# A change to a kernel

A Trainium2 kernel in raw Bass. Each change is traced through the code before it is run; then its result is given, and at the end why.

## The inputs

From the reference program:

~~~python
D_MODEL = 1024
BATCH = 1
SEQ = 256
DEPTH = 2
N_BRANCH = 4
HEAD_DIM = 64
BRANCH_WIDTH = D_MODEL // N_BRANCH
N_HEADS = BRANCH_WIDTH // HEAD_DIM
NORM_EPS = 1e-6
RW_DECAY_LORA = 64
RW_AAA_LORA = 64
RW_GATE_LORA = 128
RW_DECAY_SCALE = 0.606531
RW_LN_EPS = 64e-5
SB_BLOCK = 128
RET_CHUNK = 128
RET_GN_EPS = 1e-5
ROPE_BASE = 10000.0
CONV_WIDTH = 31
CONV_LN_EPS = 1e-5
D_FF = 2816
N_EXPERTS = 8
TOP_K = 2
D_FF_EXPERT = 1408
MOE_BLOCK = 256
RW_IN = 3 * BRANCH_WIDTH + RW_DECAY_LORA + RW_AAA_LORA + RW_GATE_LORA
SB_IN = 3 * BRANCH_WIDTH
RET_IN = 4 * BRANCH_WIDTH
CONV_IN = 2 * BRANCH_WIDTH
N_IN = RW_IN + SB_IN + RET_IN + CONV_IN
MIX_SPLITS = [RW_IN, RW_IN + SB_IN, RW_IN + SB_IN + RET_IN]
RW_SPLITS = [BRANCH_WIDTH, 2 * BRANCH_WIDTH, 3 * BRANCH_WIDTH,
             3 * BRANCH_WIDTH + RW_DECAY_LORA, 3 * BRANCH_WIDTH + RW_DECAY_LORA + RW_AAA_LORA]
N_A_LAYERS = DEPTH // 2
N_B_LAYERS = DEPTH - N_A_LAYERS
LRU_WIDTH = D_MODEL
LRU_HEADS = 8
def setup_inputs(seed=0):
    out = dict(first_inputs(seed))
    for name, value in second_inputs(seed + 1).items():
        if name != "x":
            out[name + "_2"] = value
    return out
def setup_inputs(seed=0):
    import zlib
    import numpy as np
    out = dict(_drawn_inputs(seed))
    spreads = {}
    factors = {'rw_k_k': 3.069,
     'rw_ln_b': 8.0,
     'conv_b': 4.878,
     'conv_ln_b': 8.0,
     'a_norm_2': 5.052,
     'a_gate_b_2': 8.0,
     'kv_norm_2': 8.0,
     'k_norm_2': 8.0,
     'cmp_pos_2': 28.139,
     'cmp_b1_2': 51.428,
     'cmp_b2_2': 37.368,
     'b_norm_2': 8.0,
     'b_gate_b_2': 64.0,
     'q_norm_2': 8.0,
     'f_norm_2': 3.169}
    for name, (base, spread) in spreads.items():
        noise = np.random.default_rng([zlib.crc32(name.encode()), seed]).standard_normal(out[name].shape)
        drawn = base * np.exp(spread * noise) if base else spread * noise
        out[name] = __import__('jax').numpy.asarray(drawn.astype(out[name].dtype))
    for name, factor in factors.items():
        out[name] = (out[name] * factor).astype(out[name].dtype)
    return out
~~~

## The kernel

This version passes the check below. Parts that the changes do not touch are left out, as marked.

~~~python
from contextlib import ExitStack
import numpy as np
import concourse.bass as bass
from concourse import mybir
F32 = mybir.dt.float32
F32R = mybir.dt.float32r
I32 = mybir.dt.int32
U32 = mybir.dt.uint32
ALU = mybir.AluOpType
ACT = mybir.ActivationFunctionType
AX = mybir.AxisListType.X
P = 128
T = 256
TT = T // P
D = 1024
KT = D // P
HD = 64
NH = 4
NHQ = 16
G = 4
# ... lines 21 to 33 left out
CB, CS = 32, 16
NC = (T - CB) // CS + 1
# ... lines 36 to 67 left out
        self.first, self.raw, self.cols, self.slot, self.high = {}, [], [], [], []
# ... lines 69 to 105 left out
    def at(self, name, i=0):
        return self.first[name] + i
# ... lines 108 to 115 left out
    place, at = {}, 0
# ... lines 117 to 120 left out
CONSTS, N_CONSTS = columns([
# ... lines 122 to 131 left out
PARAMS, N_PARAMS = columns(
# ... lines 133 to 137 left out
def constant_arrays():
    c = np.zeros((P, N_CONSTS), np.float32)
    def put(name, a):
        at, n = CONSTS[name]
# ... lines 142 to 157 left out
    swap = np.zeros((P, P), np.float32)
# ... lines 159 to 192 left out
    def put(name, v, rows=slice(0, P)):
        at, n = PARAMS[name]
# ... lines 195 to 232 left out
    units = []
# ... lines 234 to 265 left out
        for half in (BRANCH_ORDER[:2], BRANCH_ORDER[2:]):
# ... lines 267 to 299 left out
class Steps:
    def __init__(self, sem, *names):
        self.sem, self.names, self.count = sem, names, 0
    def at(self, name, rnd=0):
        return rnd * len(self.names) + self.names.index(name) + 1
    def mark(self, ins, name, rnd=0):
        self.count += 1
        assert self.count == self.at(name, rnd), (name, rnd, self.count)
        ins.then_inc(self.sem, 1)
        return self.count
class Chain:
    def __init__(self, eng, sem):
        self.eng, self.sem, self.count = eng, sem, 0
# ... lines 313 to 321 left out
    def run(self, ins, steps=None, name=None, rnd=0):
        if steps is None:
            self.count += 1
            ins.then_inc(self.sem, 1)
            self.eng.wait_ge(self.sem, self.count)
        else:
            self.eng.wait_ge(steps.sem, steps.mark(ins, name, rnd))
def build(nc, stream, consts_in, params_in, x_in, out):
    units = Units()
    assert units.count == stream.shape[0]
    with ExitStack() as ctx:
        def sb(name, shape, dt=F32):
            return ctx.enter_context(nc.sbuf_tensor(name, shape, dt))
        def sem(name):
            return ctx.enter_context(nc.semaphore(name))
# ... lines 337 to 345 left out
        consts = sb("consts", [P, N_CONSTS])
# ... lines 347 to 351 left out
        rows = nc.dram_tensor("normed_rows", (T, D), F32, kind="Internal").ap()
        top_index = sb("top_index", [P, TT, 8], U32)
        glu = sb("glu", [P, 2, T])
        with ExitStack() as shared:
            def split_operand(name, shape, dt=F32R):
                return shared.enter_context(nc.sbuf_tensor(name, shape, dt))
# ... lines 358 to 367 left out
        with ExitStack() as shared:
            queries_at = 18944
            shared.enter_context(nc.sbuf_tensor("up_to_queries", [P, queries_at], F32))
# ... lines 371 to 373 left out
        banks = ctx.enter_context(nc.psum_tensor("banks", [P, 8, 512], F32))
        def const(name, *index):
            at, n = CONSTS[name]
            return consts[:, at:at + n]
        def par(name, i=0, n=1, rows=slice(0, P)):
            at, _ = PARAMS[name]
            return params[rows, at + i:at + i + n]
        def w(at, *dims, rows=slice(0, P)):
            n = 1
            for d in dims:
                n *= d
            ap = work[rows, at:at + n]
            return ap if len(dims) == 1 else ap.rearrange(
                "p (a b) -> p a b" if len(dims) == 2 else "p (a b c) -> p a b c", **dict(zip("abc", dims)))
        def bank(b, n=1, rows=slice(0, P)):
            return banks[rows, b:b + n, :].rearrange("p a b -> p (a b)")
        def grid(ap, a):
            return ap.rearrange("p (a b) -> p a b", a=a)
        PAIR = 2 * T + 2 * P
        def diagonals(s):
            return grid(s[:, 0:2 * T], 2)[:, :, 0:P], grid(s[:, 2 * T:PAIR], 2)
        def matrix(h, c):
            return (h % 2) * 4 + 2 * c + h // 2
        def half(r):
            return slice(HD * r, HD * r + HD)
# ... lines 399 to 416 left out
        def q_scale_pair(i):
            return grid(q_scale, 2)[:, :, 8 * i:8 * i + 8]
        def branch_bank(n):
            return banks[:, 6 + n % 2 if n < 8 else (6, 7, 4, 5)[n % 4], :]
        def fill_bank(n):
            return banks[:, 6 + n % 2, :]
        flat_hidden = hidden[:, :, :].rearrange("p a b -> p (a b)")
        gathered = grid(flat_hidden[:, 0:KT * CAP], KT)
        sel = grid(flat_hidden[:, 1024:1024 + TT * CAP], TT)
        token_hidden = grid(flat_hidden[:, 1280:1280 + 4 * P], 2)
# ... lines 427 to 430 left out
        result_parts = (h_hi[:, 4:8, :].rearrange("p a b -> p (a b)"), h_lo[:, 4:8, :].rearrange("p a b -> p (a b)"))
        hidden_parts = (g_hi[:, :, :].rearrange("p a (b s) -> p (a b) s", b=2),
                        g_lo[:, :, :].rearrange("p a (b s) -> p (a b) s", b=2))
        chosen, slot, gate_of = (w(WORK - 96 + 32 * i, TT, 16) for i in range(3))
        KC, EXW, HIDN, KR, KD, VSW, QR, GA, KCM, VCM = 0, 2048, 3968, 4224, 6272, 8320, 9344, 11392, 11520, 11584
        HB, KSQ, QSQ = 12288, 14336, 16896
        Y_AT, Z_IN, R_AT, GI_AT, A_AT, XR_AT, TH_AT = 0, 2048, 8192, 10240, 12288, 18944, 20992
        Q_BANK = (6, 7, 4, 5)
        def q_means(i):
            return banks[:, i, 256:288]
        x_loaded = [sem(f"x_loaded{a}") for a in range(TT)]
        first_loaded, tables_loaded = sem("first_loaded"), sem("tables_loaded")
        landed = [sem(f"landed{i}") for i in range(RING_FIXED + RING_MORE)]
        unit_hi, unit_lo, unit_used = sem("unit_hi"), sem("unit_lo"), sem("unit_used")
        stored = sem("stored")
        v_chain, a_chain = sem("v_chain"), sem("a_chain")
        norm_squares, norm_offset, norm_root = sem("norm_squares"), sem("norm_offset"), sem("norm_root")
        NORM_V = Steps(sem("norm_vector"), "diagonal0", "diagonal1")
        NORM_P = Steps(sem("norm_products"), *[f"pair{a}{q}" for a in range(TT) for q in range(KT // 2)])
# ... lines 450 to 452 left out
        RW_P = Steps(sem("rw_products"), "lora", "squares", "bonus", "mats0", "mats1",
                     "X0", *[f"{s}{n}" for n in range(1, LEVELS) for s in ("T", "X")],
                     "w0", "u0", "state", "w1", "u1", "y", "mean", "var")
        RW_V = Steps(sem("rw_vector"), "mixed", "k_squared", "decays", "operands", "bonus_used", "mats0", "mats1", "cleared",
                     *[f"X{n}" for n in range(LEVELS)], "state", "y", "centred", "done")
        RW_A = Steps(sem("rw_scalar"), "lora", "sigmoids", "norm", "exps", "rows", *[f"T{n}" for n in range(1, LEVELS)],
                     "w0", "u0", "w1", "u1", "dev")
        RW_G = Steps(sem("rw_masks"), "zeroed", *[f"M{n}" for n in range(LEVELS)])
        SB_P = Steps(sem("sb_products"), "means", "scales", "scores0", "scores1", "suffix0", "suffix1", "out")
        SB_V = Steps(sem("sb_vector"), "squares", "scales", "qk", "softplus0", "read0", "softplus1", "logs0", "logs1")
        SB_A = Steps(sem("sb_scalar"), "roots", "scores0", "ln0", "scores1", "ln1", "weights0", "weights1", "done")
        RET_P = Steps(sem("ret_products"), "rotated", "scores0", "scores1", "out", "mean", "var")
        RET_V = Steps(sem("ret_vector"), "qk", "scores0", "scores1", "y", "centred", "done")
        RET_A = Steps(sem("ret_scalar"), "silu", "dev")
        CV_P = Steps(sem("conv_products"), "mean", "var")
        CV_V = Steps(sem("conv_vector"), "conv", "centred", "affine")
        CV_A = Steps(sem("conv_scalar"), "sigmoid", "dev", "done")
# ... lines 470 to 474 left out
        input_hi, input_lo = sem("input_hi"), sem("input_lo")
        hidden_hi, hidden_lo = sem("hidden_hi"), sem("hidden_lo")
        out_tile = sem("out_tile")
        RT_P = Steps(sem("router_products"), "logits", "slots")
        RT_V = Steps(sem("router_vector"), "chosen", "gap", "flag", "gates")
# ... lines 480 to 487 left out
        RT_A = Steps(sem("router_scalar"), "exp")
        ain_out = sem("ain_out")
        ag_full, ag_out = sem("lru_gate_full"), sem("lru_gate_out")
        lru_conv = sem("lru_conv")
        LR_V = Steps(sem("lru_vector"), "rate", "square0", "done0", "square1", "done1")
        LR_A = Steps(sem("lru_scalar"), "lambda", "exps0", "root0", "exps1", "root1")
# ... lines 494 to 505 stand in the diff
        CA_P = Steps(sem("cmp_at_products"), "scores")
        CA_V = Steps(sem("cmp_at_vector"), "shifted", "probs")
        CA_A = Steps(sem("cmp_at_scalar"), "exps")
        FIRST_EXPERT = {"dense": 0, "moe": 2, "f0": 2 + NE, "f1": 4 + NE}
        MOE_UNITS = PART_UNITS
        SPLIT = {"dense": 0, "f0": 1, "f1": 2}
# ... lines 512 to 524 left out
        TASKS = [(g, a, b) for g in range(G) for a in range(TT) for b in range(2)]
        def at_s(k):
            return w((HB, HB + 1024, queries_at, queries_at + 2560)[k % 4], 4, P * (TASKS[k][1] + 1))
        def at_t(k):
            return w(1024 * (k % 4), 1024)
        def at_result(u):
            return grid(bank(6)[:, 2 * P * (u % 2):2 * P * (u % 2) + 2 * P], 2)
# ... lines 532 to 534 left out
        def at_cmp_t(u):
            return w(19968 + 512 * (u % 2), 512, rows=slice(0, NC))
# ... lines 537 to 551 left out
        def _(sp):
            sp.dma_start(x[:, 0, :], x_in[0, 0:P, :]).then_inc(x_loaded[0], 16)
            sp.dma_start(consts[:, 0:FIRST_CONSTS], consts_in[:, 0:FIRST_CONSTS]).then_inc(first_loaded, 16)
            sp.dma_start(params[:, 0:KT], params_in[:, 0:KT]).then_inc(first_loaded, 16)
            sp.dma_start(x[:, 1, :], x_in[0, P:T, :]).then_inc(x_loaded[1], 16)
            WORK_FREE = {units.at("dense"): (merged_lo, 4), units.at("moe"): (merged_lo, 8),
                         units.at("f0"): (LR_V.sem, LR_V.at("done1")),
                         units.at("f1"): (merged_lo, ATTENDED + 2 * G)}
# ... lines 560 to 571 left out
            sp.dma_start(consts[:, FIRST_CONSTS:], consts_in[:, FIRST_CONSTS:]).then_inc(tables_loaded, 16)
# ... lines 573 to 581 left out
        def _(pool):
# ... lines 583 to 591 left out
            for l in range(2):
# ... lines 593 to 596 left out
                for n in range(LEVELS):
# ... lines 598 to 601 left out
                    at, _ = CONSTS["levels"]
# ... lines 603 to 621 left out
        def _(act):
            chain = Chain(act, a_chain)
            run = chain.run
            def f(out_, in_, func, **kw):
                return act.activation(out_, in_, func, **kw)
            def square(n, a, c):
# ... lines 628 to 638 left out
                if c == 0:
                    if n == 0:
                        act.wait_ge(first_loaded, 32)
                    f(small[:, 6 + a:7 + a], small[:, 2 + a:3 + a], ACT.Identity,
                      bias=const("rms_eps")).then_inc(norm_offset, 1)
                else:
                    act.wait_ge(norm_offset, 2 * n + a + 1)
                    f(small[:, 8 + a:9 + a], small[:, 4 + a:5 + a], ACT.Sqrt,
                      bias=small[:, 6 + a:7 + a]).then_inc(norm_root, 1)
# ... lines 648 to 659 left out
            def split(g):
                act.wait_ge(landed[units.slot[g]], units.landing[g])
                if units.high_before[g] is not None:
                    act.wait_ge(unit_used, units.high_before[g] + 1)
                f(hi_of(g), ring_of(g), ACT.Copy).then_inc(unit_hi, 1)
# ... lines 665 to 694 left out
            def win(l, q):
                act.wait_ge(unit_used, units.at(f"win{l}", q) + 1)
                src = fill_bank(q)
                if q in (10, 11):
                    dst, src = vt[:, :, 256 * (q - 10):256 * (q - 10) + 256], grid(src, 2)
# ... lines 700 to 702 left out
            def gate(l, n):
# ... lines 704 to 706 left out
                f(w(gate_at(n), 512), fill_bank(n), ACT.Sigmoid).then_inc(gate_out, 1)
# ... lines 708 to 743 left out
            def side(l, name):
                if name[:-1] == "sb_scores":
                    r = int(name[-1])
                    z, ln = w(Z_AT[r], PAIR), w(LN_AT[r], PAIR)
                    act.wait_ge(SB_P.sem, SB_P.at(f"scores{r}", l))
# ... lines 749 to 773 left out
            def mixers(l):
# ... lines 775 to 832 left out
                out0 = units.at(f"out{l}")
# ... lines 834 to 840 left out
            def ffn_split(name):
# ... lines 842 to 848 left out
                for h in range(2):
                    for t in range(FT):
# ... lines 851 to 853 left out
                        f(glu[:, t % 2, :], banks[:, 4 + t % 4, 0:T], ACT.Silu).then_inc(glu_silu, 1)
                        split_to(u + 3 + min(u, 2))
                    split_to(PART_UNITS * (h + 1) + 4)
            def experts_crowded():
                base, first = units.at("moe"), FIRST_EXPERT["moe"]
                for e in range(NE):
                    for t in range(FT):
# ... lines 861 to 865 left out
                        f(glu[:, t % 2, :], banks[:, 4 + t % 4, 0:T], ACT.Silu).then_inc(glu_silu, 1)
# ... lines 867 to 886 left out
            def moe_hidden(e, j):
# ... lines 888 to 890 left out
                f(hidden_parts[0][:, FT * (e % 2) + 2 * j:FT * (e % 2) + 2 * j + n, :],
                  grid(bank(2 + s % 2)[:, 0:n * P], n), ACT.Copy).then_inc(moe_hidden_hi, 1)
            def moe_silu_of(e, j):
# ... lines 894 to 898 left out
                f(glu[:, s % 2, 0:n], banks[:, s % 2, 0:n], ACT.Silu).then_inc(moe_silu, 1)
# ... lines 900 to 905 left out
            def experts_short():
# ... lines 907 to 910 left out
                for e in range(NE):
# ... lines 912 to 929 left out
                    if e == NE - 1:
                        split(units.at("lru_in"))
# ... lines 932 to 934 left out
            def lru():
                run(f(small[:, 16:24], par("a_lambda", 0, KT), ACT.Abs))
                run(f(small[:, 16:24], small[:, 16:24], ACT.Exp, scale=-1.0), LR_A, "lambda")
                def evict(n):
                    act.wait_ge(unit_used, units.recurrent(n) + 1)
                    if n < 4:
                        dst = w(Z_IN, KT, T + 4)[:, 2 * n:2 * n + 2, 3:3 + T]
                        ins = f(dst, grid(banks[:, 4 + n, :], 2), ACT.Copy)
                    else:
                        ins = f(w(Y_AT + 512 * (n - 4), 512), banks[:, n - 4, :], ACT.Gelu_apprx_tanh)
                    chain.to(ins, ain_out, n + 1)
                    if n < 5:
                        split(units.recurrent(n + 3))
# ... lines 948 to 950 left out
                for i in range(2):
                    heads = range(4 * i, 4 * i + 4)
                    for h in heads:
# ... lines 954 to 957 left out
                        src = banks[:, 4 + h % 4, :]
                        f(w(R_AT + h * T, T), src[:, 0:T], ACT.Sigmoid, bias=par("a_gate_b", h))
                        chain.to(f(w(GI_AT + h * T, T), src[:, T:2 * T], ACT.Sigmoid, bias=par("a_gate_b", KT + h)),
# ... lines 961 to 969 left out
            def lru_root(i):
                act.wait_ge(LR_V.sem, LR_V.at(f"square{i}"))
                v = w(TH_AT + 1024 * i, 1024)
                run(f(v, v, ACT.Sqrt), LR_A, f"root{i}")
            def keys_and_queries():
                first = units.at("kv")
                for n in range(6):
                    act.wait_ge(unit_used, first + n + 1)
                    if n < 2:
                        src = grid(banks[:, 4 + n, :], 2)
                        dst = w(KC + 1024 * n, G, T)
                        for r in range(2):
                            f(dst[0:HD, r::2, :], src[half(r), :, :], ACT.Copy)
                            ins = f(dst[HD:P, r::2, 0:T - 1], src[half(r), :, 1:T], ACT.Copy)
                    elif n < 4:
                        ins = f(w(KR + 512 * (n - 2), 512), banks[:, 4 + n, :], ACT.Copy)
                    else:
                        ins = f(w(VSW, TT, 512)[:, :, 256 * (n - 4):256 * (n - 4) + 256], grid(banks[:, n, :], 2), ACT.Copy)
                    chain.to(ins, kv_out, n + 1)
                    if n == 0:
                        act.wait_ge(Q_V.sem, Q_V.at("input"))
                        run(f(hb_hi[:, :, :], w(HB, KT, T), ACT.Copy), Q_A, "input")
                    if n < 5:
                        split(first + n + 3)
                act.wait_ge(KV_P.sem, KV_P.at("k_mean"))
                run(f(w(KSQ, 1024), bank(2, 2), ACT.Sqrt, bias=const("rms_eps")), KV_A, "k_norm")
                query(0)
                query(1)
                hidden_layer(0)
# ... lines 999 to 1022 stand in the diff
                for m in range(2):
                    ins = f(w(HIDN + 128 * v + 64 * m, G * NC), bank(v)[:, 64 * m:64 * m + G * NC],
                            ACT.Gelu_apprx_tanh, bias=par("cmp_b1", 2 * v + m))
                run(ins, KV_A, f"hidden{v}")
            def query_unit(q):
                return units.at("query_a", q) if q < 2 else units.at("query_b", q - 2)
            def query(q):
                act.wait_ge(unit_used, query_unit(q) + 1)
                f(w(QSQ + 512 * q, 512), banks[:, Q_BANK[q], :], ACT.Square)
                run(f(w(QR + 512 * q, 512), banks[:, Q_BANK[q], :], ACT.Copy, scale=par("q_norm")), Q_A, f"out{q}")
            def query_norm(i):
                act.wait_ge(Q_P.sem, Q_P.at(f"mean{i}"))
                run(f(q_scale_pair(i), grid(q_means(i), 2)[:, :, 8 * i:8 * i + 8], ACT.Sqrt,
                      bias=const("rms_eps")), Q_A, f"norm{i}")
            def at_exp(k):
                act.wait_ge(at_masked, k + 1)
                for h in range(4):
                    s = at_s(k)[:, h, :]
                    c = 4 * (k % 4) + h
                    ins = f(s, s, ACT.Exp, bias=small[:, 32 + c:33 + c], scale=q_scale_of(TASKS[k][1], TASKS[k][0], h),
                            accum_out=small[:, 48 + c:49 + c])
                ins.then_inc(at_exps, 1)
            def at_copy(k):
                g, a, b = TASKS[k]
# ... lines 1047 to 1050 left out
                if b:
                    f(at_cmp_t(k // 2), bank(7, rows=slice(0, NC)), ACT.Copy)
# ... lines 1053 to 1056 left out
            def attention():
                for slot in range(len(TASKS) + 4):
                    if slot < len(TASKS):
# ... lines 1060 to 1065 left out
                    if 0 <= slot - 2 < len(TASKS):
                        at_copy(slot - 2)
                    if slot == len(TASKS):
                        split(units.at("out3", 3))
# ... lines 1070 to 1095 left out
        def _(pe):
            def mm(out_, lhsT, rhs, start=True, stop=True, **kw):
                return pe.matmul(out_, lhsT, rhs, start=start, stop=stop, **kw)
# ... lines 1099 to 1111 left out
            def feature_tile(out_, g, c, src=INPUT, norm=None):
                for k in range(KT):
                    if norm is not None and k % 2 == 0:
                        pe.wait_ge(input_lo, input_part(norm, TT - 1, k // 2))
# ... lines 1116 to 1273 left out
            def scores(q, k, r):
# ... lines 1275 to 1342 left out
                pe.wait_ge(RW_A.sem, RW_A.at("rows", l))
# ... lines 1344 to 1563 left out
            def moe_turn_selection(e):
# ... lines 1565 to 1569 left out
                elif e == 0:
                    pe.wait_ge(RT_V.sem, RT_V.at("gates"))
# ... lines 1572 to 1596 left out
            def experts_short():
                for e in range(NE):
                    pe.wait_ge(moe_input_lo, e + 1)
                    for j in range(IN_SLABS):
# ... lines 1601 to 1605 left out
                        for i in range(parts):
                            g = MOE_UNITS * e + 2 * j + i
                            moe_wait_unit(g)
                            for q in range(KT // parts):
                                k = q + i * (KT // parts)
                                ins = split_mm(banks[:, s % 2, 0:n], [v[:, k, :] for v in input_parts],
# ... lines 1612 to 1637 left out
            def lru():
                g_ = units.at("lru_gate")
                def columns_of(n):
                    out_ = banks[:, 4 + n if n < 4 else n - 4, :]
                    two_tiles(units.recurrent(n), out_, norm=None if n else 4).then_inc(unit_used, 1)
                def gates_of(heads):
                    for h in heads:
# ... lines 1645 to 1649 left out
                        for g in range(2):
                            ins = mm(banks[:, 4 + h % 4, g * T:g * T + T], raw_rows(g_, 2 * KT)[:, 2 * h + g, :],
# ... lines 1652 to 1662 left out
            def hidden_layer(v):
# ... lines 1664 to 1666 left out
                if v == 0:
                    pe.wait_ge(KV_V.sem, KV_V.at("windows"))
                for m in range(2):
                    for j in range(CB // 2):
                        ins = mm(bank(v)[:, 64 * m:64 * m + G * NC], raw_rows(first + j // 8, 8)[:, j % 8, m * P:m * P + P],
                                 w(EXW + 960 * v + j * G * NC, G * NC), j == 0, j == CB // 2 - 1)
                ins.then_inc(unit_used, 2)
            def query(q):
                pe.wait_ge(kv_out, 4 if q < 2 else 6)
                if q == 0:
                    pe.wait_ge(Q_V.sem, Q_V.at("input_lo"))
                g = units.at("query_a", q) if q < 2 else units.at("query_b", q - 2)
                split_ready(g)
                for j in range(2):
                    for k in range(KT):
                        if q == 2:
# ... lines 1683 to 1688 stand in the diff
            def gate_step(n):
                a, k = n // KT, n % KT
                o = bank(0)[:, a * 48:a * 48 + 48]
                if n == 0:
                    pe.wait_ge(KV_A.sem, KV_A.at("hidden0"))
                mm(o, w(HB, KT, T)[:, k, a * P:a * P + P], par("gate_w", k * 48, 48), k == 0, False)
                if k == KT - 1:
                    at, _ = CONSTS["ones"]
                    ins = mm(o, consts[0:1, at:at + P], par("gate_b", 0, 48, slice(0, 1)), False, True)
                    if a == TT - 1:
                        Q_P.mark(ins, "gates")
            def mean_step(i, n):
                if n >= 4 * TT:
                    return
                if n == 0:
                    pe.wait_ge(Q_A.sem, Q_A.at(f"out{2 * i + 1}"))
                t, a = n // TT, n % TT
                at = 16 * a + 4 * (2 * i + t // 2) + t % 2
# ... lines 1707 to 1718 stand in the diff
                for n in range(4):
                    two_tiles(units.at("kv", n), banks[:, 4 + n, :], norm=None if n else 6).then_inc(unit_used, 1)
                for c in range(2):
                    pe.wait_ge(kv_out, c + 1)
                    token_tiles(units.at("kv", 4 + c), banks[:, 4 + c, :]).then_inc(unit_used, 1)
                pe.wait_ge(KV_V.sem, KV_V.at("k_squares"))
                for j in range(2):
                    ins = mm(bank(2 + j), const("head_mean"), w(KSQ + 512 * j, 512))
                KV_P.mark(ins, "k_mean")
                query(0)
                query(1)
                pe.wait_ge(KV_V.sem, KV_V.at("k_normed"))
                for j in range(2):
                    ins = mm(bank(2 + j), const("swap"), w(KR + 512 * j, 512))
                KV_P.mark(ins, "k_rot")
                hidden_layer(0)
                query_rot(0)
                hidden_layer(1)
                query(2)
                pe.wait_ge(KV_A.sem, KV_A.at("hidden1"))
                pe.wait_ge(KV_V.sem, KV_V.at("k_rope"))
                for m in range(2):
# ... lines 1741 to 1759 stand in the diff
                if k >= 2:
                    pe.wait_ge(at_masked, k - 1)
                for t in range(2):
                    for r in range(2):
                        ins = mm(bank(2 * (k % 2) + r)[:, t * n:t * n + n],
                                 w(QR + (2 * g + t) * T + a * P, P, rows=half(r)),
                                 w(KD + 1024 * b + g * T, n, rows=half(r)))
                ins.then_inc(at_scores, 1)
            def at_turn(k):
                g, a, b = TASKS[k]
# ... lines 1770 to 1774 left out
                if b:
                    for r in range(2):
                        for t in range(2):
                            i = 2 * r + t
                            pe.transpose(bank(7, rows=slice(0, NC))[:, i * P:i * P + P],
                                         w(CMP_S, 4, 8 * NC)[:, 2 * r + a, (2 * g + t) * NC:(2 * g + t) * NC + NC],
# ... lines 1781 to 1787 left out
            def at_sum(u):
# ... lines 1789 to 1793 left out
                for t in range(2):
                    o = [bank(6, rows=half(r))[:, (2 * (u % 2) + t) * P:(2 * (u % 2) + t) * P + P] for r in range(2)]
                    for r in range(2):
                        mm(o[r], w(VCM + g * HD, HD, rows=slice(0, NC)),
                           at_cmp_t(u)[:, (2 * r + t) * P:(2 * r + t) * P + P], True, False)
                    for b in range(2):
                        for c in range(a + 1):
                            for r in range(2):
                                at = (2 * r + t) * n + c * P
                                ins = mm(o[r], w(VSW + 512 * c + 256 * b + g * HD, HD), at_t(2 * u + b)[:, at:at + P],
# ... lines 1804 to 1826 stand in the diff
            for l in range(2):
                norm_after_ffn(2 * l)
                mixers(l)
                def merged_ready(k):
                    if k % 2 == 0:
                        pe.wait_ge(merged_lo, 4 * l + k // 2 + 1)
                project(l, merged_ready)
                if l == 0:
                    ffn_split("dense", 1)
                else:
# ... lines 1837 to 1839 left out
                    for a in range(TT):
                        mm(bank(1)[:, a * NE:a * NE + NE], const("strict"), chosen[:, a, 0:NE], True, a == 0)
                        if a:
                            mm(bank(1)[:, a * NE:a * NE + NE], const("ones"), chosen[:, 0, 0:NE], False, True)
                    for a in range(TT):
                        ins = mm(bank(1)[:, 2 * NE:3 * NE], const("ones"), chosen[:, a, 0:NE], a == 0, a == 1)
# ... lines 1846 to 1859 left out
            def attended(k):
                if k == 0:
                    pe.wait_ge(merged_lo, ATTENDED + 2 * G)
# ... lines 1863 to 1865 left out
        def _(dve):
# ... lines 1867 to 1874 left out
            def low(g):
                dve.wait_ge(unit_hi, units.splits[g])
                tt(lo_of(g), ring_of(g), hi_of(g).bitcast(F32), SUB).then_inc(unit_lo, 1)
            def ffn_split(name, next_norm=None, following=None):
# ... lines 1879 to 1885 left out
                for h in range(2):
                    first = FIRST_EXPERT[name] + h
                    for t in range(FT):
                        u = PART_UNITS * h + t
                        dve.wait_ge(glu_silu, first * FT + t + 1)
                        tt(hidden[:, t, :], glu[:, t % 2, :], banks[:, 4 + t % 4, T:2 * T], MUL).then_inc(glu_done, 1)
# ... lines 1892 to 1896 left out
                    for b in range(4):
# ... lines 1898 to 1904 left out
                        tt(xs, xs, banks[:, b, :], ADD).then_inc(ffn_added, 1)
# ... lines 1906 to 1912 left out
            def norm_out(n, a, gain):
                if n in SPLIT_NORMS:
                    for q in range(KT // 2):
# ... lines 1916 to 1919 left out
                        ins.then_inc(input_lo, 1)
                else:
                    dve.wait_ge(NORM_P.sem, NORM_P.at(f"pair{a}1", n))
                    g = par(gain, 0, KT // 2).unsqueeze(2).to_broadcast([P, KT // 2, P])
                    tt(hT[:, 0:KT // 2, a * P:a * P + P], grid(bank(2 * a), 4), g, MUL).then_inc(hT_first, 1)
# ... lines 1925 to 1934 left out
            def project_and_norm(r, gain, following=None):
                n = 2 * r + 1
                def add(a, c):
# ... lines 1938 to 1942 left out
                    tt(xs, xs, banks[:, 2 * a + c, :], ADD).then_inc(proj_added, 1)
# ... lines 1944 to 1988 left out
                    run(dve.tensor_tensor_scan(c[:, s], const("ones"), sw[:, s], 0.0, MUL, ADD))
# ... lines 1990 to 2072 left out
            def rotate(dst, rot, cos, sin, tmp, groups, steps, name, rnd=0):
                run(tt(tmp, rot, bc(sin, groups), MUL))
                run(tt(dst, dst, bc(cos, groups), MUL))
                run(tt(dst, dst, tmp, ADD), steps, name, rnd)
# ... lines 2077 to 2091 left out
            def side(l, name):
# ... lines 2093 to 2118 left out
                elif name[:-1] == "ret_scores":
# ... lines 2120 to 2122 left out
                    dve.wait_ge(RET_P.sem, RET_P.at(f"scores{r}", l))
# ... lines 2124 to 2193 left out
            def mixers(l):
                first, out0 = units.at(f"win{l}"), units.at(f"out{l}")
# ... lines 2196 to 2303 left out
                run(dve.tensor_copy(gate_of[:, :, 0:NE], router_gates[:, :, :]), RT_V, "gates")
# ... lines 2305 to 2337 left out
            def moe_glu_of(e, j):
# ... lines 2339 to 2343 left out
                tt(token_hidden[:, s % 2, 0:n], glu[:, s % 2, 0:n], banks[:, s % 2, n:2 * n], MUL).then_inc(moe_glu, 1)
# ... lines 2345 to 2402 left out
            def experts_crowded():
                base, first = units.at("moe"), FIRST_EXPERT["moe"]
                for e in range(NE):
                    for t in range(FT):
                        dve.wait_ge(glu_silu, (e + first) * FT + t + 1)
                        tt(hidden[:, t, :], glu[:, t % 2, :], banks[:, 4 + t % 4, T:2 * T], MUL).then_inc(glu_done, 1)
                    dve.wait_ge(unit_used, base + PART_UNITS * (e + 1))
                    dve.wait_ge(ffn_added, (e + first) * 4 + 1)
                    for b in range(4):
                        xs = x[:, b // 2, (b % 2) * 512:(b % 2) * 512 + 512]
                        stt(xs, banks[:, b, :], router_gates[:, b // 2, e:e + 1], xs, MUL, ADD).then_inc(ffn_added, 1)
# ... lines 2414 to 2417 left out
            def lru():
# ... lines 2419 to 2437 left out
                for q in range(4):
                    low(units.recurrent(q + 3))
                    dve.wait_ge(ain_out, q + 1)
                    for i in range(TAPS2):
                        for k in range(2 * q, 2 * q + 2):
                            wk = par("a_conv_w", k * TAPS2 + i)
                            if i == 0:
                                ins = ts(xr[:, k, :], z[:, k, i:i + T], wk, par("a_conv_b", k), MUL, ADD)
# ... lines 2446 to 2452 left out
                for i in range(2):
# ... lines 2454 to 2462 left out
                    for h in range(KT // 2):
                        s_ = slice(h * T, h * T + T)
# ... lines 2465 to 2468 left out
            def query_scale(i):
                dve.wait_ge(Q_A.sem, Q_A.at(f"norm{i}"))
                run(dve.reciprocal(q_scale_pair(i), q_scale_pair(i)))
                run(ts(q_scale_pair(i), q_scale_pair(i), HD ** -0.5, None, MUL), Q_V, f"scale{i}")
            def query_rope(i):
                dve.wait_ge(Q_P.sem, Q_P.at(f"rot{i}"))
                rotate(w(QR + 1024 * i, 4, T), grid(bank(Q_BANK[2 * i], 2), 4), const("cos"), const("sin"),
                       w(KSQ, 4, T), 4, Q_V, f"rope{i}")
            def keys_and_queries():
                kv0 = units.at("kv")
                for i in range(2 * TT):
                    a, ks = i // 2, slice(4 * (i % 2), 4 * (i % 2) + 4)
                    g = par("b_norm", 4 * (i % 2), 4).unsqueeze(2).to_broadcast([P, 4, P])
                    ins = tt(w(HB, KT, T)[:, ks, a * P:a * P + P], grid(bank(i), 4), g, MUL)
                run(ins, Q_V, "input")
                low(kv0 + 3)
                dve.wait_ge(Q_A.sem, Q_A.at("input"))
                run(tt(hb_lo[:, :, :], w(HB, KT, T), hb_hi[:, :, :].bitcast(F32), SUB), Q_V, "input_lo")
                low(kv0 + 4)
                dve.wait_ge(kv_out, 2)
                for v in range(2):
                    src = w(KC + 1024 * v, G, T).rearrange("p g (n s) -> p s g n", s=CS)
                    for j in range(2):
                        pos = par("cmp_pos", 16 * v + 8 * j, 8).unsqueeze(2).unsqueeze(3).to_broadcast([P, 8, G, NC])
                        ins = tt(w(EXW + 960 * v + 480 * j, 8, G, NC), src[:, 0::2, :, j:j + NC], pos, ADD)
                run(ins, KV_V, "windows")
# ... lines 2495 to 2497 left out
                run(tt(root, k, k, MUL), KV_V, "k_squares")
                for i in range(2):
                    low(units.at("query_a", i))
                dve.wait_ge(KV_A.sem, KV_A.at("k_norm"))
                run(dve.reciprocal(root, root))
                for b in range(2):
                    kb = k[:, 512 * b:512 * b + 512]
                    ins = stt(kb, kb, par("k_norm", 1 + b), root[:, 512 * b:512 * b + 512], MUL, MUL)
                run(ins, KV_V, "k_normed")
                dve.wait_ge(KV_P.sem, KV_P.at("k_rot"))
                rotate(w(KR, 4, T), grid(bank(2, 2), 4), const("cos"), const("sin"), w(KSQ, 4, T), 4,
                       KV_V, "k_rope")
                low(units.at("query_b"))
                query_rope(0)
                low(units.at("query_b", 1))
# ... lines 2513 to 2531 stand in the diff
            def at_mask(k):
                g, a, b = TASKS[k]
                n = P * (a + 1)
                at, _ = CONSTS["causal_add"]
                mask = consts[:, at + (1 - a) * P:at + 2 * P]
                dve.wait_ge(at_scores, k + 1)
                if k >= 4:
                    dve.wait_ge(at_turned, k - 3)
                s = at_s(k)
                for r in range(2):
                    ins = tt(s[:, 2 * r:2 * r + 2, :], grid(bank(2 * (k % 2) + r)[:, 0:2 * n], 2), bc(mask, 2), ADD)
                run(ins)
                c = 4 * (k % 4)
                least = small[:, 32 + c:36 + c]
                run(dve.tensor_reduce(least, s, AX, MAX, negate=True))
                tt(least, least, q_scale_of(a, g), MUL).then_inc(at_masked, 1)
            def at_norm(k):
                g, a, b = TASKS[k]
                c = 4 * (k % 4)
                dve.wait_ge(at_exps, k + 1)
                wt = small[:, 48 + c:52 + c]
                run(dve.reciprocal(wt, wt))
                ga = w(GA + 48 * a, 3, 16)[:, b + 1, 4 * g:4 * g + 4].rearrange("p (t r) -> p r t", t=2)
                run(tt(grid(wt, 2), grid(wt, 2), ga, MUL))
                s = at_s(k)
                tt(s, s, wt.unsqueeze(2).to_broadcast([P, 4, P * (a + 1)]), MUL).then_inc(at_probs, 1)
            def cmp_mask():
                dve.wait_ge(CA_P.sem, CA_P.at("scores"))
                for r in range(2):
                    for a in range(TT):
                        src = bank(4 + r)[:, 8 * a * NC:8 * (a + 1) * NC].rearrange("p (g t n) -> p g t n", g=G, t=2)
                        scale = q_scale[:, 16 * a:16 * a + 16].rearrange("p (g r t) -> p g r t", g=G, r=2)[:, :, r, :]
                        ins = tt(w(CMP_S + 240 * r + 120 * a, G, 2, NC), src,
                                 scale.unsqueeze(3).to_broadcast([P, G, 2, NC]), MUL)
                run(ins)
                for r in range(2):
                    for a in range(TT):
                        part = w(CMP_S + 240 * r + 120 * a, 8, NC)
                        ins = tt(part, part, bc(grid(const("cmp_add"), 2)[:, a, :], 8), ADD)
                run(ins)
                s = w(CMP_S, 32, NC)
                run(dve.tensor_reduce(small[:, 64:96], s, AX, MAX))
                run(tt(s, s, small[:, 64:96].unsqueeze(2).to_broadcast([P, 32, NC]), SUB), CA_V, "shifted")
            def cmp_norm():
                dve.wait_ge(CA_A.sem, CA_A.at("exps"))
                s, wt = w(CMP_S, 32, NC), small[:, 96:128]
                run(dve.tensor_reduce(wt, s, AX, ADD))
                run(dve.reciprocal(wt, wt))
                for r in range(2):
                    wr = grid(wt, 2)[:, r, :]
                    ga = w(GA, 2, 3, 16)[:, :, 0, :].rearrange("p a (j r) -> p a j r", r=2)[:, :, :, r]
                    ins = tt(grid(wr, 2), grid(wr, 2), ga, MUL)
                run(ins)
                for r in range(2):
                    for a in range(TT):
                        sr = w(CMP_S + 240 * r + 120 * a, 8, NC)
                        ins = tt(sr, sr, bc(grid(const("cmp_keep"), 2)[:, a, :], 8), MUL)
                run(ins)
# ... lines 2590 to 2597 stand in the diff
                    if 0 <= slot - 1 < len(TASKS):
                        at_norm(slot - 1)
                    if slot == 1:
                        cmp_norm()
                    if slot % 2 and slot >= 5:
                        at_low((slot - 5) // 2)
                    if slot == len(TASKS):
                        for i in range(1, NPROJ):
                            low(units.at("out3", i))
# ... lines 2607 to 2638 left out
~~~

## The check

Each version is built for the chip and then run in the instruction-level simulator with its race detector on. The run must end, and the outputs must be finite and agree with the reference within bounds. A version can fail by a data race, a semaphore race, a deadlock, NaN or inf, wrong values, a read of memory that it has not written, or a refusal by the build. The simulator fills memory that was never written with NaN and refuses most reads of bytes that still belong to an earlier tile. The race detector takes semaphore waits and drains, with what follows from them, as order. Queue order serves between TensorE's matmuls and transposes, except in the row-tile case below; on another engine it does not order a compute instruction's write after an earlier compute instruction's read, whatever the distance. It also counts as data races, when nothing orders them, two engines on one PSUM bank and 32-partition quadrant, reads included; two matmuls from different row tiles of one tiling mode into one bank and quadrant; and two Pool instructions in which different Q7 cores both read or both write the same 16 partitions, the cores being counted from each operand's start partition. A wait on an engine's compute instruction covers its earlier compute instructions. Most reads of SBUF or PSUM bytes last written under another tensor's name are refused, padding included.

## Change 1, to the kernel above

~~~diff
--- before.py
+++ after.py
@@ -494,12 +494,11 @@
         kv_out = sem("kv_out")
         KV_V = Steps(sem("kv_vector"), "windows", "k_squares", "k_normed", "k_rope", "cmp_squares", "cmp_normed",
                      "cmp_rope", "v_cmp")
-        KV_P = Steps(sem("kv_products"), "k_mean", "k_rot", "k_cmp", "cmp_mean", "cmp_rot",
-                     "v_cmp")
-        KV_A = Steps(sem("kv_scalar"), "k_norm", "hidden0", "hidden1", "k_cmp", "k_copies", "cmp_norm")
-        Q_P = Steps(sem("q_products"), "rot0", "gates", "mean0", "mean1", "rot1")
-        Q_A = Steps(sem("q_scalar"), "input", "out0", "out1", "out2", "out3", "norm0", "gates", "norm1")
-        Q_V = Steps(sem("q_vector"), "input", "input_lo", "rope0", "rope1", "scale0", "scale1")
+        KV_P = Steps(sem("kv_products"), "k_mean", "k_rot", "k_cmp", "cmp_mean", "v_cmp", "cmp_rot")
+        KV_A = Steps(sem("kv_scalar"), "k_norm", "hidden0", "hidden1", "k_copies", "k_cmp", "cmp_norm")
+        Q_P = Steps(sem("q_products"), "rot0", "gates", "mean0", "rot1", "mean1")
+        Q_A = Steps(sem("q_scalar"), "input", "out0", "out1", "out2", "gates", "norm0", "out3", "norm1")
+        Q_V = Steps(sem("q_vector"), "input", "input_lo", "rope0", "scale0", "rope1", "scale1")
         at_scores, at_turned, at_out = sem("at_scores"), sem("at_turned"), sem("at_out")
         at_masked, at_probs = sem("at_masked"), sem("at_probs")
         at_exps, at_copied = sem("at_exps"), sem("at_copied")
@@ -999,24 +998,23 @@
                 split(units.at("query_b"))
                 hidden_layer(1)
                 split(units.at("query_b", 1))
-                query(2)
-                act.wait_ge(KV_P.sem, KV_P.at("k_cmp"))
-                run(f(w(KCM, G * NC), bank(2)[:, 0:G * NC], ACT.Identity, bias=par("cmp_b2k")), KV_A, "k_cmp")
                 act.wait_ge(KV_V.sem, KV_V.at("k_rope"))
                 for b in range(2):
                     for d in range(2):
                         for r in range(2):
                             ins = f(w(KD + 1024 * b, G, T)[half(d), r::2, :], w(KR + 512 * b, 2, T)[half(r), :, :], ACT.Copy)
                 run(ins, KV_A, "k_copies")
-                split(units.at("out3"))
-                query(3)
-                query_norm(0)
+                query(2)
+                act.wait_ge(KV_P.sem, KV_P.at("k_cmp"))
+                run(f(w(KCM, G * NC), bank(2)[:, 0:G * NC], ACT.Identity, bias=par("cmp_b2k")), KV_A, "k_cmp")
+                act.wait_ge(Q_P.sem, Q_P.at("gates"))
+                run(f(w(GA, 96), bank(0)[:, 0:96], ACT.Sigmoid), Q_A, "gates")
                 act.wait_ge(KV_P.sem, KV_P.at("cmp_mean"))
                 run(f(w(EXW, G * NC), bank(3)[:, 0:G * NC], ACT.Sqrt, bias=const("rms_eps")), KV_A, "cmp_norm")
-                act.wait_ge(Q_P.sem, Q_P.at("gates"))
-                run(f(w(GA, 96), bank(0)[:, 0:96], ACT.Sigmoid), Q_A, "gates")
+                query_norm(0)
+                query(3)
                 query_norm(1)
-                for i in range(1, 3):
+                for i in range(3):
                     split(units.at("out3", i))
             def hidden_layer(v):
                 act.wait_ge(unit_used, units.at("cmp", 2 * v + 1) + 1)
@@ -1683,6 +1681,7 @@
                             gate_step(KT * j + k)
                         elif q == 3:
                             mean_step(0, KT * j + k)
+                            cmp_step(KT * j + k)
                         ins = split_mm(banks[:, Q_BANK[q], j * T:j * T + T], parts_of(g, 2 * P * k + j * P, P),
                                        [v[:, k, :] for v in LOWER], k == 0, k == KT - 1)
                 ins.then_inc(unit_used, 1)
@@ -1707,12 +1706,22 @@
                 ins = mm(q_means(i)[:, at:at + 3:2], w(QSQ + (4 * i + t) * T + a * P, P), const("head_mean")[:, 0:P:HD])
                 if n == 4 * TT - 1:
                     Q_P.mark(ins, f"mean{i}")
+            def cmp_step(n):
+                if n == 4 * TT:
+                    pe.wait_ge(KV_V.sem, KV_V.at("cmp_squares"))
+                    KV_P.mark(mm(bank(3)[:, 0:G * NC], const("head_mean"), w(EXW, G * NC)), "cmp_mean")
+                g = n - 4 * TT - 1
+                if 0 <= g < G:
+                    at, _ = CONSTS["ones"]
+                    o = bank(3, rows=slice(0, NC))[:, 256 + g * HD:256 + g * HD + HD]
+                    for m in range(2):
+                        mm(o, w(HIDN + 128 + 64 * m + g * NC, NC), par("cmp_w2v", m * HD, HD), m == 0, False)
+                    ins = mm(o, consts[0:1, at:at + NC], par("cmp_b2v", 0, HD, slice(0, 1)), False, True)
+                    if g == G - 1:
+                        KV_P.mark(ins, "v_cmp")
             def query_rot(i):
                 pe.wait_ge(Q_A.sem, Q_A.at(f"out{2 * i + 1}"))
                 for j in range(2):
-                    if i:
-                        for n in range(4 * j, 4 * j + 4):
-                            mean_step(i, n)
                     ins = mm(bank(Q_BANK[2 * i + j]), const("swap"), w(QR + 1024 * i + 512 * j, 512))
                 Q_P.mark(ins, f"rot{i}")
             def keys_and_queries():
@@ -1741,19 +1750,8 @@
                     ins = mm(bank(2)[:, 0:G * NC], par("cmp_w2k", m * P, P), w(HIDN + 64 * m, G * NC), m == 0, m == 1)
                 KV_P.mark(ins, "k_cmp")
                 query(3)
-                pe.wait_ge(KV_V.sem, KV_V.at("cmp_squares"))
-                KV_P.mark(mm(bank(3)[:, 0:G * NC], const("head_mean"), w(EXW, G * NC)), "cmp_mean")
-                query_rot(1)
                 pe.wait_ge(KV_V.sem, KV_V.at("cmp_normed"))
-                KV_P.mark(mm(bank(2)[:, 0:G * NC], const("swap"), w(KCM, G * NC)), "cmp_rot")
-                r = slice(0, NC)
-                for g in range(G):
-                    o = bank(3, rows=r)[:, g * HD:g * HD + HD]
-                    for m in range(2):
-                        mm(o, w(HIDN + 128 + 64 * m + g * NC, NC), par("cmp_w2v", m * HD, HD), m == 0, False)
-                    at, _ = CONSTS["ones"]
-                    ins = mm(o, consts[0:1, at:at + NC], par("cmp_b2v", 0, HD, slice(0, 1)), False, True)
-                KV_P.mark(ins, "v_cmp")
+                KV_P.mark(mm(bank(2)[:, 256:256 + G * NC], const("swap"), w(KCM, G * NC)), "cmp_rot")
             def at_score(k):
                 g, a, b = TASKS[k]
                 n = P * (a + 1)
@@ -1804,23 +1802,33 @@
                                          False, b == 1 and c == a)
                 ins.then_inc(at_out, 1)
             def attention():
+                def cmp_scores(i):
+                    for a in range(TT):
+                        for j in range(KT // 2 * i, KT // 2 * (i + 1)):
+                            for r in range(2):
+                                ins = mm(bank(4 + r)[:, (8 * a + j) * NC:(8 * a + j) * NC + NC],
+                                         w(QR + j * T + a * P, P, rows=half(r)), w(KCM + (j // 2) * NC, NC, rows=half(r)))
+                    return ins
                 pe.wait_ge(KV_A.sem, KV_A.at("k_copies"))
                 pe.wait_ge(Q_V.sem, Q_V.at("rope0"))
+                pe.wait_ge(Q_A.sem, Q_A.at("norm0"))
+                at_score(0)
+                query_rot(1)
+                for n in range(4):
+                    mean_step(1, n)
+                at_score(1)
+                for n in range(4, 8):
+                    mean_step(1, n)
+                pe.wait_ge(KV_V.sem, KV_V.at("v_cmp"))
+                pe.wait_ge(Q_V.sem, Q_V.at("rope1"))
+                cmp_scores(0)
                 pe.wait_ge(Q_A.sem, Q_A.at("norm1"))
-                at_score(0)
-                pe.wait_ge(KV_V.sem, KV_V.at("v_cmp"))
-                at_score(1)
-                pe.wait_ge(Q_V.sem, Q_V.at("rope1"))
-                for a in range(TT):
-                    for j in range(KT):
-                        for r in range(2):
-                            ins = mm(bank(4 + r)[:, (8 * a + j) * NC:(8 * a + j) * NC + NC],
-                                     w(QR + j * T + a * P, P, rows=half(r)), w(KCM + (j // 2) * NC, NC, rows=half(r)))
-                CA_P.mark(ins, "scores")
+                at_score(2)
+                CA_P.mark(cmp_scores(1), "scores")
                 for slot in range(len(TASKS) + 4):
                     if 0 <= slot - 2 < len(TASKS):
                         at_turn(slot - 2)
-                    if slot + 2 < len(TASKS):
+                    if 3 <= slot + 2 < len(TASKS):
                         at_score(slot + 2)
                     if slot % 2 == 0 and slot >= 4:
                         at_sum(slot // 2 - 2)
@@ -2513,19 +2521,16 @@
                 dve.wait_ge(KV_A.sem, KV_A.at("k_cmp"))
                 k, sq = w(KCM, G * NC), w(EXW, G * NC)
                 run(tt(sq, k, k, MUL), KV_V, "cmp_squares")
-                low(units.at("out3"))
                 dve.wait_ge(KV_A.sem, KV_A.at("cmp_norm"))
                 run(dve.reciprocal(sq, sq))
                 run(stt(k, k, par("k_norm", 0), sq, MUL, MUL), KV_V, "cmp_normed")
+                query_scale(0)
                 dve.wait_ge(KV_P.sem, KV_P.at("cmp_rot"))
-                rotate(w(KCM, G, NC), grid(bank(2)[:, 0:G * NC], G), const("cos_cmp"), const("sin_cmp"),
+                rotate(w(KCM, G, NC), grid(bank(2)[:, 256:256 + G * NC], G), const("cos_cmp"), const("sin_cmp"),
                        w(EXW, G, NC), G, KV_V, "cmp_rope")
                 dve.wait_ge(KV_P.sem, KV_P.at("v_cmp"))
                 r = slice(0, NC)
-                run(dve.tensor_copy(w(VCM, G * HD, rows=r), bank(3, rows=r)[:, 0:G * HD]), KV_V, "v_cmp")
-                query_rope(1)
-                query_scale(0)
-                query_scale(1)
+                run(dve.tensor_copy(w(VCM, G * HD, rows=r), bank(3, rows=r)[:, 256:256 + G * HD]), KV_V, "v_cmp")
             def at_low(u):
                 dve.wait_ge(merged_hi, ATTENDED + u + 1)
                 tt(at_part(m_lo, u), at_result(u), at_part(m_hi, u).bitcast(F32), SUB).then_inc(merged_lo, 1)
@@ -2590,8 +2595,12 @@
                 run(tt(s, s, wt.unsqueeze(2).to_broadcast([P, 32, NC]), MUL), CA_V, "probs")
             def attention():
                 at_mask(0)
+                query_rope(1)
+                at_mask(1)
+                query_scale(1)
+                low(units.at("out3"))
                 for slot in range(len(TASKS) + 4):
-                    if slot + 1 < len(TASKS):
+                    if 2 <= slot + 1 < len(TASKS):
                         at_mask(slot + 1)
                     if slot == 0:
                         cmp_mask()
~~~

### Trace

1. Hunks in the diff's order.
 - Step lists: the names in KV_P, KV_A, Q_P, Q_A and Q_V are reordered.
 - Scalar `keys_and_queries`: k_copies moves ahead of query(2); the gates sigmoid (bank 0) moves ahead of cmp_norm (bank 3); query_norm(0) moves ahead of query(3); all out3 splits go to the end.
 - Tensor `query(3)`: adds `cmp_step(KT * j + k)`.
 - New `cmp_step`: cmp_mean to bank 3 cols 0:60; v_cmp to bank 3, rows 0:15, cols 256:512. `query_rot` loses the mean steps.
 - Tensor `keys_and_queries` tail: cmp_mean, query_rot(1) and v_cmp leave; cmp_rot goes to bank 2 cols 256:316.
 - Tensor `attention`: at_score(0), rot1, the mean1 steps (bank 1 cols 256:288), at_score(1), cmp_scores(0), at_score(2), cmp_scores(1).
 - Vector `keys_and_queries`: query_scale(0) moves up, to just after cmp_normed; query_rope(1), query_scale(1) and low(out3) move out; new bank columns.
 - Vector `attention`: at_mask(0), query_rope(1), at_mask(1), query_scale(1), low(out3); loop bounds change.

2. Do the marks meet their asserts?
 - Scalar Q_A: input, out0, out1, out2, gates, norm0, out3, norm1. KV_A: k_norm, hidden0, hidden1, k_copies, k_cmp, cmp_norm. Both match.
 - Tensor KV_P: k_mean, k_rot, k_cmp, then in query(3) cmp_mean at n=8 and v_cmp at n=12, then cmp_rot. Q_P: rot0, gates at n=15 of query(2), mean0 at n=7 of query(3), rot1, mean1. Both match.
 - Vector Q_V: rope0, scale0, rope1, scale1. It matches, so no assert fires on these lists.

3. Can query(3) deadlock at n=8 on cmp_squares? Vector reaches cmp_squares after KV_A "k_cmp". Scalar gives that after query(2) and KV_P "k_cmp", both issued by Tensor before query(3). The split of query_b unit 1 comes earlier on Scalar, after hidden_layer(1). No cycle here.

4. Can the attention start deadlock? Tensor waits for k_copies, rope0 and norm0. norm0 needs mean0, marked at n=7. query_rot(1) waits for out3, which Scalar gives once query(3) has raised unit_used. Then at_score(1) has k < 2 and no wait. rope1 needs at_mask(0), which needs at_scores 1, and rot1; both are issued earlier. norm1 needs mean1, issued before the wait. at_score(2) waits `at_masked` >= 1, and at_mask(0) supplies it. In the loop, slot 1 issues at_score(3) on at_masked >= 2, supplied by at_mask(1). The last trip with work, slot 29, issues score 31. It ends.

5. The v_cmp matmuls are next. Their removed block stood after `pe.wait_ge(KV_V.sem, KV_V.at("cmp_normed"))`. Vector gives cmp_normed only after waiting for KV_A "cmp_norm", so the Scalar read of bank 3 was finished by then. In `cmp_step`, n=8 waits for cmp_squares and marks cmp_mean on bank 3 cols 0:60. At n=9, g = 9 - 8 - 1 = 0, and `mm(o, w(HIDN + 128 ...` writes bank 3, partitions 0:15, cols 256:320. No wait stands between. n=10, 11, 12 write g=1, 2, 3, also with no wait.

6. Who else touches bank 3 then? Scalar: `act.wait_ge(KV_P.sem, KV_P.at("cmp_mean"))`, then the Sqrt of `bank(3)[:, 0:G * NC]` on all 128 partitions, quadrant 0 included. That wait is met by the n=8 matmul. Is anything ordering the n=9..12 writes before the Sqrt, or after it? Scalar does not wait for v_cmp, and Tensor does not wait for cmp_norm until the cmp_normed wait after query(3). The columns are disjoint (0:60 against 256:512), but the Trainium skill's PSUM page puts the hazard at bank × quadrant, disjoint columns included. The two engines are unordered on bank 3, quadrant 0. This is a fault.

7. Are the operands of v_cmp ready? HIDN + 128 is written by hidden1, and Tensor waits for KV_A "hidden1" before k_cmp. Yes. Bank 3's earlier reader, Vector's k_rot rotation, is covered by the k_rope wait.

8. cmp_rot in bank 2 cols 256:316: the Scalar k_cmp read of bank 2 precedes cmp_squares, cmp_norm and cmp_normed, so the wait for cmp_normed covers it. at_score(1) then writes banks 2 and 3 cols 0:256. Vector reads cmp_rot in bank 2 and v_cmp in bank 3. Is at_score(1) ordered after those reads? The wait for KV_V "v_cmp" used to stand before at_score(1); now it stands after it. Tensor's earlier waits are k_copies, rope0, norm0 and out3, none of which follows Vector's cmp_rope or v_cmp. A second unordered pair, on banks 2 and 3.

9. Mean steps of pair 1: `q_means(1)` is bank 1 cols 256:288. at_score(0) writes bank 1 cols 0:256 (r=1) and raises at_scores to 1, upon which at_mask(0) reads bank 1. mean_step(1, n) waits only for out3, so its writes are unordered with that read. Scalar's query_norm(1) read of bank 1 waits only for mean1, so it is also unordered with at_mask(0). A third place.

10. at_score(2) has n=256 and fills bank 1 to col 512, over q_means(1). The wait for norm1 stands before it, and at_masked >= 1 covers at_mask(0). This one is ordered. at_score(0) on bank 0 comes after norm0, which follows the gates read on Scalar, so that is ordered too.

11. Ranking: the marks and progress hold, and no printed operand breaks a hardware rule. Three PSUM bank conflicts are left. The first met is in query(3): v_cmp writes to bank 3 against Scalar's cmp_norm Sqrt, released by the matmul just ahead. Order by semaphores is missing on every schedule. The values may well come out right, but the detector should report a data race.

Verdict before the run: it fails with a data race (chance of passing: 3 in 100).

### Result

The version failed with a data race.

~~~text
PsumBankConflict: PSUM bank conflict (core 0): Activation READ(banks) and the earlier PE WRITE(banks) both use PSUM bank 0, partitions 0-31, and nothing orders them: the earlier instruction is PE instruction #10044 and engine Activation is only synchronized with PE instructions through #10019.
Prior Instruction I-17005 :  PE Matmult out=[dt.float32@banks_set+261:[[4096, 128], [2, 2]]] in=[dt.float32@consts_set+262:[[4202, 128], [64, 2]], dt.float32@work_set+17664:[[23336, 128], [1, 128]]] start_tensor_calc=True stop_tensor_calc=True tile_size=(128, 128) tile_position=(0, 0) 
Current Instruction I-3518 : ACT Activation wait:S[q_products]>=2 out=[dt.float32@work_set+11392:[[23336, 128], [1, 96]]] in=[dt.float32@banks_set:[[4096, 128], [1, 96]], 0, 1, 0] func=ActivationFunctionType.Sigmoid  update:S[q_scalar]++1
~~~

## Trying a fix

Activation I-3518 is the gates sigmoid: it waits only for q_products >= 2 ("gates") and reads bank 0, columns 0:96. PE #10044 (I-17005) writes bank 0 at 261 = 256 + 5 from work column 17664 = QSQ + 3 * 256, so it is mean_step(0, 6) in query(3), while Activation is synchronized through #10019 only. The change moved the sigmoid ahead of cmp_norm, whose cmp_mean wait had covered these steps. Waiting for "mean0" orders the read after all of them, and norm0 already holds back at_score(0). Steps 6, 8 and 9 found the same slip elsewhere: v_cmp needs a wait for cmp_norm, and at_score(1) and the pair-1 mean steps need Vector's reads of banks 1 to 3 finished. One wait for at_masked >= 1 covers these, since at_mask(0) follows v_cmp on Vector.

~~~diff
--- before.py
+++ after.py
@@ -1008,5 +1008,5 @@
                 act.wait_ge(KV_P.sem, KV_P.at("k_cmp"))
                 run(f(w(KCM, G * NC), bank(2)[:, 0:G * NC], ACT.Identity, bias=par("cmp_b2k")), KV_A, "k_cmp")
-                act.wait_ge(Q_P.sem, Q_P.at("gates"))
+                act.wait_ge(Q_P.sem, Q_P.at("mean0"))
                 run(f(w(GA, 96), bank(0)[:, 0:96], ACT.Sigmoid), Q_A, "gates")
                 act.wait_ge(KV_P.sem, KV_P.at("cmp_mean"))
@@ -1712,4 +1712,6 @@
                     KV_P.mark(mm(bank(3)[:, 0:G * NC], const("head_mean"), w(EXW, G * NC)), "cmp_mean")
                 g = n - 4 * TT - 1
+                if g == 0:
+                    pe.wait_ge(KV_A.sem, KV_A.at("cmp_norm"))
                 if 0 <= g < G:
                     at, _ = CONSTS["ones"]
@@ -1815,4 +1817,5 @@
                 at_score(0)
                 query_rot(1)
+                pe.wait_ge(at_masked, 1)
                 for n in range(4):
                     mean_step(1, n)
~~~

The three waits order every printed pair on banks 0 to 3. None closes a cycle: mean0 is marked at n=7, cmp_norm needs only that and cmp_mean at n=8, and at_mask(0) needs norm0, cmp_rot, v_cmp and at_score(0), all supplied before the new wait. norm1 then follows at_mask(0) through mean1. Step counts and columns stay as they are. What remains is a conflict in left-out lines, such as the ring's splits or the place of CMP_S. Chance of passing: 80 in 100.

The patched version passed the check.

The run confirms that the three waits together leave no reported fault; no run tested one alone, and the patched version was not run on a chip. The patch cures the fault by real order. It gives up the overlap of v_cmp with the `cmp_norm` Sqrt, and `at_score(1)` and the second means now wait for `at_mask(0)`. The forecast's "needs only that and cmp_mean" is false: Scalar first waits for Vector's `k_rope` and for the `query(2)` products too. Tensor waits for `k_rope` and issues those products before `query(3)`, so no cycle follows.

## Why change 1 failed

The rule comes from the stated check and the Trainium skill's PSUM page: two engines on one bank and 32-partition quadrant collide even at disjoint columns. Before the change the `mean0` wait in `query_norm(0)` also stood ahead of the Sigmoid. The skill page says that such an overlap raises `PSUM_COLLISION` and that readers mostly get wrong data, so a run on a chip can go wrong whenever the two coincide (not run).

The trace in hindsight. The outcome was reached by another cause: no step tests the Sigmoid against `mean_step(0, n)` on bank 0. Step 6 decided the forecast with a pair on bank 3.

Step 4, "slot 29, issues score 31", is false: TASKS has 4·2·2 = 16 entries, so slot 13 issues score 15. Step 11, "Three PSUM bank conflicts are left", is false: bank 0 makes four. Its "first met" is false too: the means start at n=0, v_cmp at n=9. Step 1 lists the mean1 steps ahead of `at_score(1)`, but the last four of the eight come after it.

By the printed waits, steps 6, 8 and 9 name further real conflicts, none shown by the run. The patched version orders them: v_cmp starts after `cmp_norm`, and the second means and `at_score(1)` come after the wait for `at_masked` >= 1.

To carry over. When a PSUM read moves earlier on its engine, list every access by another engine, after the write that the read waits for, to any column of that bank in the quadrants read. Find the semaphore order that puts each one before or after the read, and check what the waits that the read used to stand behind had covered.
